# A change to a kernel

A Trainium2 kernel in raw Bass. Each change is traced through the code before it is run; then its result is given, and at the end why.

## The inputs

From the reference program:

~~~python
D_MODEL = 1024
BATCH = 1
SEQ = 512
DEPTH = 1
DEC_BATCH = 8
DEC_SEQ = 1
PAST_LEN = 4096
PAGE_SIZE = 128
S5_GROUP = 16
S5_GROUPS = D_MODEL // 32
S5_WIDTH = S5_GROUPS * S5_GROUP
S5_STATE = 64
S5_DT_MIN = 0.001
S5_DT_MAX = 0.1
M2_INNER = D_MODEL
M2_HEADDIM = 64
M2_HEADS = M2_INNER // M2_HEADDIM
M2_GROUPS = 4
M2_HPG = M2_HEADS // M2_GROUPS
M2_STATE = 128
M2_CONV = 4
M2_CHUNK = 128
M2_CONV_DIM = M2_INNER + 2 * M2_GROUPS * M2_STATE
M2_DT_MIN = 0.001
M2_DT_MAX = 0.1
PEER_HEADS = 8
PEER_NKEYS = 128
PEER_TOPK = 16
PEER_DKEY = 256
PEER_DHALF = PEER_DKEY // 2
PEER_EXPERTS = PEER_NKEYS * PEER_NKEYS
PEER_BLOCK = 128
IN_DIM = S5_WIDTH + M2_INNER + M2_CONV_DIM + M2_HEADS + 2 * D_MODEL
NORM_EPS = 1e-6
GNORM_EPS = 1e-5
kernel_name = "hybrid_s5_ssd_peer_decode_step"
~~~

The reference program's inputs, by name, type and shape:

~~~text
x_prompt: float32 [1, 512, 1024]
x_sample: float32 [8, 1, 1024]
state_s5_re: float32 [1, 8, 32, 64]
state_s5_im: float32 [1, 8, 32, 64]
state_ssm: float32 [1, 8, 16, 64, 128]
state_conv: float32 [1, 8, 3, 2048]
c_prompt: float32 [1, 1024]
c_sample: float32 [8, 1024]
w_ada: float32 [1, 1024, 6144]
b_ada: float32 [1, 6144]
g_norm1: float32 [1, 1024]
g_norm2: float32 [1, 1024]
w_in: float32 [1, 1024, 5648]
s5_a_re: float32 [1, 32, 64]
s5_a_im: float32 [1, 32, 64]
s5_log_dt: float32 [1, 32]
s5_b_re: float32 [1, 32, 64, 16]
s5_b_im: float32 [1, 32, 64, 16]
s5_c_re: float32 [1, 32, 16, 64]
s5_c_im: float32 [1, 32, 16, 64]
s5_d: float32 [1, 32, 16]
s5_w_glu: float32 [1, 512, 512]
s5_b_glu: float32 [1, 512]
w_branch_a: float32 [1, 512, 1024]
conv_w: float32 [1, 4, 2048]
conv_b: float32 [1, 2048]
dt_bias: float32 [1, 16]
a_log: float32 [1, 16]
d_skip: float32 [1, 16]
g_ssm_norm: float32 [1, 1024]
w_branch_b: float32 [1, 1024, 1024]
w_out: float32 [1, 1024, 1024]
w_query: float32 [1, 1024, 2048]
sub_keys: float32 [1, 8, 2, 128, 128]
expert_down: float32 [1, 16384, 1024]
expert_up: float32 [1, 16384, 1024]
g_final: float32 [1024]
w_ada_final: float32 [1024, 2048]
b_ada_final: float32 [2048]
~~~

## The kernel

This version passes the check below. Parts that the changes do not touch are left out, as marked.

~~~python
import math
from contextlib import ExitStack
import numpy as np
import concourse.bass as bass
from concourse import mybir
F32 = mybir.dt.float32
U32 = mybir.dt.uint32
I32 = mybir.dt.int32
ALU = mybir.AluOpType
ACT = mybir.ActivationFunctionType
AX_X = mybir.AxisListType.X
P = 128
D = 1024
KD = D // P
L = 512
NS = 8
T = L + NS
NB = L // P
HALF = T // 2
NC_ROWS = NS + 1
# ... lines 21 to 31 left out
NH = 16
# ... lines 33 to 36 left out
PH = 8
NK = 128
TOPK = 16
# ... lines 40 to 43 left out
        self.eng, self.sem, self.n = eng, sem, 0
# ... lines 45 to 59 left out
class Map:
    W = 53000
    IDENT = 0
    ONES = 128
    HT = 256
    ZS = HT + KD * T
    GB = ZS + KD * T
    MG = GB + KD * T
# ... lines 68 to 72 left out
    SC = H2 + 5 * D
    SCS = SC + NB * PH * 2 * NK
# ... lines 75 to 77 left out
def w_in_columns(A, c0, n=512):
# ... lines 79 to 83 left out
def constants(nc, mem, sem):
    ident, ones = mem(Map.IDENT, P), mem(Map.ONES, P)
    s_const = sem("s_const")
    with nc.Block() as block:
        @block.gpsimd
        def _(pool):
# ... lines 90 to 93 left out
def stage_condition(nc, mem, sem, ps, A, mod_d, s_first):
    M = Map.LOCAL
    ring = [mem(M + i * 2 * 2048, 2, 2048) for i in range(4)]
# ... lines 97 to 101 left out
    sc = mem(M, D, rows=NC_ROWS); M += D
# ... lines 103 to 108 left out
    scale = mem(Map.GB, 2, D)
    hT = mem(Map.HT, KD, T)
    ident = mem(Map.IDENT, P)
# ... lines 112 to 116 left out
    s_rows = sem("cd_rows")
    s_zero, s_sq, s_var, s_rstd = sem("cd_zero"), sem("cd_sq"), sem("cd_var"), sem("cd_rstd")
# ... lines 119 to 121 left out
    def rows_of(b):
        return P if b < NB else NS
    def strip(j, rows=NC_ROWS):
        return slice(32 * j, 32 * j + rows)
    with nc.Block() as block:
        @block.sync
        def _(sp):
# ... lines 129 to 132 left out
            def load_w(n):
                i, q = n // 4, n % 4
                src = wa[:, 2 * q:2 * q + 2, 2048 * i:2048 * i + 2048] if i < 3 else wf[:, 2 * q:2 * q + 2, :]
# ... lines 136 to 150 left out
        def _(act):
# ... lines 152 to 188 left out
        def _(pe):
# ... lines 190 to 204 left out
            def turn(n):
                b, half = hparts[n]
# ... lines 207 to 220 left out
        def _(dve):
# ... lines 222 to 257 left out
NLEV = 9
V_MAG, V_AR, V_AI, V_FR, V_FI, V_COS = 0, 1, 2, 3, 4, 5
V_SIN = V_COS + NLEV
NV = V_SIN + NLEV
def stage_s5(nc, mem, sem, ps, A, O, s_first, s_ssd):
    hT, zs, gB, mg = (mem(m, KD, T) for m in (Map.HT, Map.ZS, Map.GB, Map.MG))
    ident = mem(Map.IDENT, P)
    M = Map.LOCAL
    def take(n):
        nonlocal M
        M += n
        return M - n
    gA = mem(take(KD * T), KD, T)
    ring = [mem(take(KD * 512), KD, 512) for _ in range(2)]
# ... lines 272 to 275 left out
    CTW = NS5 * P + P
# ... lines 277 to 280 left out
    par = mem(parbase, NV, P, rows=NS5)
# ... lines 282 to 302 left out
    tt = [mem(at + i * 2048, NS5, P) for at in (Map.ZS, Map.MG) for i in range(2)]
# ... lines 304 to 312 left out
    s_exp, s_ang, s_trig, s_parok = sem("s5_exp"), sem("s5_ang"), sem("s5_trig"), sem("s5_parok")
# ... lines 314 to 316 left out
    s_y, s_yread, s_g, s_gelu = sem("s5_y"), sem("s5_yread"), sem("s5_g"), sem("s5_gelu")
    s_new, s_glu, s_sig, s_ya, s_br, s_brread = (sem("s5_" + n) for n in ("new", "glu", "sig", "ya", "br", "brread"))
    s_bb, s_ops, s_ocp, s_out, s_dve, s_fin = (sem("s5_" + n) for n in ("bb", "ops", "ocp", "out", "dve", "fin"))
# ... lines 320 to 330 left out
    with nc.Block() as block:
        @block.sync
        def _(sp):
# ... lines 334 to 361 left out
        def _(pool):
# ... lines 363 to 378 left out
        def _(act):
# ... lines 380 to 389 left out
            sc = mem(parbase + V_COS * P, 2 * NLEV * P, rows=NS5)
# ... lines 391 to 399 left out
            for i in range(2):
                for ut in range(4):
                    for half in range(2):
                        rows = slice(64 * half, 64 * half + 64)
                        dst = mem(ct + i * CTW + 512 * ut, 4, 160)[rows, :, 16 * half:16 * half + 16]
                        src = ps[rows, 2 + i, ut * P:(ut + 1) * P].rearrange("p (q r) -> p q r", q=4)[
# ... lines 406 to 436 left out
        def _(pe):
# ... lines 438 to 555 left out
        def _(dve):
# ... lines 557 to 612 left out
            for j in range(NLEV - 1):
                m = 2 ** j
                ec, es = (PT[:, v + j, :].unsqueeze(2).to_broadcast([P, NS5, m]) for v in (V_COS, V_SIN))
                cc, ss, cs, sc = (x[:, :, 0:m] for x in tt)
# ... lines 617 to 696 left out
def stage_ssd(nc, mem, sem, ps, A, O, bc_d, s_ssd):
    hT, zs, gB, mg = (mem(m, KD, T) for m in (Map.HT, Map.ZS, Map.GB, Map.MG))
    ident, ones = mem(Map.IDENT, P), mem(Map.ONES, P)
    M = Map.LOCAL
    def take(n):
        nonlocal M
        M += n
        return M - n
# ... lines 705 to 722 left out
    M = ring_at + 2 * KD * 512
    ring = [mem(ring_at + i * KD * 512, KD, 512) for i in range(2)]
    brw = mem(ring_at, KD, D)
    dtw = mem(take(KD * NH), KD, NH)
    hp = mem(take(8), 8, rows=NH)
# ... lines 728 to 738 left out
    sq = mem(scr, KD, T)
# ... lines 740 to 759 left out
    s_yg, s_sq, s_nps, s_var, s_rt, s_yb, s_br, s_brrd = (sem("sd_" + n) for n in
                                                         ("yg", "sq", "nps", "var", "rt", "yb", "br", "brrd"))
    s_out, s_dve = sem("sd_out"), sem("sd_dve")
# ... lines 763 to 766 left out
    with nc.Block() as block:
        @block.sync
        def _(sp):
# ... lines 770 to 816 left out
        def _(pool):
            G = nc.gpsimd
# ... lines 819 to 849 left out
        def _(act):
            S = nc.scalar
# ... lines 852 to 901 left out
        def _(pe):
            mm = nc.tensor.matmul
# ... lines 904 to 1007 left out
            pe.wait_ge(s_var, NGR)
# ... lines 1009 to 1022 left out
        def _(dve):
# ... lines 1024 to 1026 left out
            stt, tt, ts = V.scalar_tensor_tensor, V.tensor_tensor, V.tensor_scalar
# ... lines 1028 to 1079 left out
            def sample(b):
# ... lines 1081 to 1085 left out
                tt(h0[b % 3], h0[b % 3], tb, ALU.add).then_inc(s_hnew, 1)
                dve.wait_ge(s_hnew, b + 1)
                tt(g4(tb), g4(h0[b % 3]), C, ALU.mult).then_inc(s_bbrd, 1)
# ... lines 1089 to 1091 left out
            for c in range(NB):
                csb = ps[:, 0:2, :].rearrange("p a (h i) -> p (a h) i", i=P)
                for half in range(2):
                    hs = slice(8 * half, 8 * half + 8)
                    dve.wait_ge(s_ecs, 2 * c + half + 1)
# ... lines 1097 to 1114 left out
                tt(xdd, xdt, lm[:, :, P - 1:P].to_broadcast([P, NH, HD]), ALU.mult).then_inc(s_xdd, 1)
# ... lines 1116 to 1129 left out
                else:
                    dve.wait_ge(s_ecs, 2 * c + 2)
                    link(tt(st, st, ecs[:, :, P - 1:P].to_broadcast([P, NH, HD]), ALU.mult))
                    tt(st, st, sps, ALU.add).then_inc(s_st, 1)
# ... lines 1134 to 1137 left out
            for k in range(KD):
                tt(cv[:, k, :], cv[:, k, :], zs[:, k, :], ALU.mult).then_inc(s_yg, 1)
            dve.wait_ge(s_yg, KD)
            def scaled(g):
                dve.wait_ge(s_rt, g + 1)
# ... lines 1143 to 1145 left out
            dve.wait_ge(s_sq, KD)
            for g in range(NGR):
                dve.wait_ge(s_nps, g + 1)
                link(ts(cols(rs[g]), two(ps[:, 2 * (g % 2):2 * (g % 2) + 2, :]), 1.0 / 256, G_EPS, ALU.mult, ALU.add))
                V.reciprocal(rs[g], rs[g]).then_inc(s_var, 1)
# ... lines 1151 to 1159 left out
class Query:
    def __init__(self, mem):
        M = Map.QUERY
        self.h2T = mem(M, KD, T); M += KD * T
        self.ring = [mem(M + i * KD * 256, KD, 256) for i in range(2)]; M += 2 * KD * 256
        self.kT = mem(M, 2 * PH, NK); M += 2 * PH * NK
        self.qT = [mem(M + i * T, T) for i in range(2)]; M += 2 * T
        self.qpad = mem(M, 2 * PH, 64); M += 2 * PH * 64
        assert M == Map.PEER
        self.sc = mem(Map.SC, NB, 2 * PH, NK)
    def load(self, eng, A, i):
        w = A["w_query"][0].rearrange("(k p) n -> p k n", p=P)
        return eng.dma_start(self.ring[i % 2], w[:, :, i * 256:(i + 1) * 256])
    def project(self, nc, ps, t):
        for k in range(KD):
            for h in range(2):
                last = nc.tensor.matmul(ps[:, 2 + h, 0:HALF], self.ring[(t // 2) % 2][:, k, (t % 2) * P:(t % 2 + 1) * P],
                                        self.h2T[:, k, h * HALF:(h + 1) * HALF], start=(k == 0), stop=(k == KD - 1))
        return last
    def keep(self, nc, ps, t):
        return nc.scalar.activation(cols(self.qT[t % 2]), two(ps[:, 2:4, :]), ACT.Copy)
    def keep_samples(self, nc, t):
        h = t // 2
# ... lines 1183 to 1192 stand in the diff
    mg = mem(Map.MG, KD, T)
    ident = mem(Map.IDENT, P)
    Q = Query(mem)
    h2T, kT = Q.h2T, Q.kT
    wo = mem(Map.HT + KD * T, KD, D)
    x1, h2 = mem(Map.X1, 5, D), mem(Map.H2, 5, D)
    scs = mem(Map.SCS, 2, NK)
    gate, scale, shift = (mem(Map.SC + i * 2 * D, 2, D) for i in range(3))
    g2, junk = mem(Map.SC + 6 * D, D), mem(Map.SC + 7 * D, D)
    M = Map.PEER
    kn = mem(M, 2 * PH, P); M += 2 * PH * P
# ... lines 1204 to 1206 left out
    s_x, s_rows, s_k = (sem("qy_" + n) for n in ("x", "rows", "k"))
    s_w = [sem(f"qy_w{i}") for i in range(2)]
    s_o, s_ord, s_x1, s_sq, s_var, s_rt, s_h2 = (sem("qy_" + n) for n in ("o", "ord", "x1", "sq", "var", "rt", "h2"))
    s_tp, s_hT, s_kp, s_kT, s_q, s_qT = (sem("qy_" + n) for n in ("tp", "hT", "kp", "kT", "q", "qT"))
    s_s, s_srd, s_zero, s_dve = (sem("qy_" + n) for n in ("s", "srd", "zero", "dve"))
    hparts = [(b, half) for b in range(5) for half in range(2)]
    def rows_of(b):
        return P if b < NB else NS
    with nc.Block() as block:
        @block.sync
        def _(sp):
# ... lines 1218 to 1220 left out
            sp.dma_start(x1[:, 0:NB, :], A["x_prompt"][0].rearrange("(b p) d -> p b d", p=P)).then_inc(s_x, 16)
            sp.dma_start(x1[0:NS, NB, :], A["x_sample"].rearrange("b s d -> (b s) d")).then_inc(s_x, 16)
            for dst, m in ((gate, 2), (shift, 3), (scale, 4)):
                sp.dma_start(dst[:, 0, :], mod_d[NS:NC_ROWS, m * D:(m + 1) * D].partition_broadcast(P)).then_inc(s_rows, 16)
                sp.dma_start(dst[0:NS, 1, :], mod_d[0:NS, m * D:(m + 1) * D]).then_inc(s_rows, 16)
            sp.dma_start(g2, A["g_norm2"][0:1, :].partition_broadcast(P)).then_inc(s_rows, 16)
            sp.dma_start(kn, A["sub_keys"][0].rearrange("h s k d -> k (h s) d")).then_inc(s_k, 16)
            for i in range(2):
                Q.load(sp, A, i).then_inc(s_w[i], 16)
        @block.gpsimd
        def _(pool):
            nc.gpsimd.memset(Q.qpad, 0.0).then_inc(s_zero, 1)
            nc.gpsimd.memset(scs, 0.0).then_inc(s_zero, 1)
        @block.scalar
        def _(act):
            S = nc.scalar
            for b in range(5):
                n = rows_of(b)
                act.wait_ge(s_x1, b + 1)
                if b:
                    act.wait_ge(s_sq, b)
                S.activation(junk[0:n, :], x1[0:n, b, :], ACT.Square, accum_out=stat[0:n, b:b + 1]).then_inc(s_sq, 1)
                act.wait_ge(s_var, b + 1)
                S.activation(rstd[0:n, b:b + 1], stat[0:n, b:b + 1], ACT.Sqrt).then_inc(s_rt, 1)
            for n, (b, half) in enumerate(hparts):
                act.wait_ge(s_tp, n + 1)
                m = rows_of(b)
                S.activation(h2T[:, 4 * half:4 * half + 4, b * P:b * P + m],
                             ps[:, 4 + n % 4, :].rearrange("p (k t) -> p k t", k=4)[:, :, 0:m], ACT.Copy).then_inc(s_hT, 1)
            for i in range(4):
                act.wait_ge(s_kp, i + 1)
                S.activation(kT[:, 4 * i:4 * i + 4, :], ps[:, 4 + i, :].rearrange("p (k t) -> p k t", k=4),
                             ACT.Copy).then_inc(s_kT, 1)
            act.wait_ge(s_zero, 2)
            for t in range(2):
                act.wait_ge(s_q, t + 1)
                Q.keep(nc, ps, t).then_inc(s_qT, 1)
                act.wait_ge(s_qT, 2 * t + 1)
                Q.keep_samples(nc, t).then_inc(s_qT, 1)
        @block.tensor
        def _(pe):
            mm = nc.tensor.matmul
# ... lines 1263 to 1285 left out
            for i in range(4):
                for j in range(4):
                    last = nc.tensor.transpose(ps[:, 4 + i, j * P:(j + 1) * P], kn[:, 4 * i + j, :], ident)
                last.then_inc(s_kp, 1)
            pe.wait_ge(s_ord, 5)
            pe.wait_ge(s_w[0], 16)
            for t in range(2):
                if t:
                    pe.wait_ge(s_qT, 1)
                Q.project(nc, ps, t).then_inc(s_q, 1)
            pe.wait_ge(s_kT, 4)
            for t in range(2):
                pe.wait_ge(s_qT, 2 * t + 2)
                Q.score(nc, ps, t).then_inc(s_s, 1)
            pe.wait_ge(s_w[1], 16)
        @block.vector
        def _(dve):
            V = nc.vector
            link = Link(dve, s_dve)
            dve.wait_ge(s_rows, 16 * 7)
            for r, n in ((0, P), (1, NS)):
                link(V.scalar_tensor_tensor(out=scale[0:n, r, :], in0=scale[0:n, r, :], scalar=1.0, in1=g2[0:n, :],
                                            op0=ALU.add, op1=ALU.mult))
            dve.wait_ge(s_x, 32)
            for b in range(5):
                n, r = rows_of(b), b // NB
                dve.wait_ge(s_o, b + 1)
                V.tensor_tensor(h2[0:n, b, :], ps[0:n, 2 * (b % 2):2 * (b % 2) + 2, :].rearrange("p a n -> p (a n)"),
                                gate[0:n, r, :], ALU.mult).then_inc(s_ord, 1)
                dve.wait_ge(s_ord, b + 1)
                V.tensor_tensor(x1[0:n, b, :], x1[0:n, b, :], h2[0:n, b, :], ALU.add).then_inc(s_x1, 1)
                dve.wait_ge(s_sq, b + 1)
                st = stat[0:n, b:b + 1]
                link(V.tensor_scalar(st, st, 1.0 / D, EPS, ALU.mult, ALU.add))
                V.reciprocal(st, st).then_inc(s_var, 1)
                dve.wait_ge(s_rt, b + 1)
                link(V.scalar_tensor_tensor(out=h2[0:n, b, :], in0=x1[0:n, b, :], scalar=rstd[0:n, b:b + 1],
                                            in1=scale[0:n, r, :], op0=ALU.mult, op1=ALU.mult))
                V.tensor_tensor(h2[0:n, b, :], h2[0:n, b, :], shift[0:n, r, :], ALU.add).then_inc(s_h2, 1)
            dve.wait_ge(s_h2, 5)
            for t in range(2):
# ... lines 1327 to 1340 stand in the diff
        nonlocal M
        M += int(np.prod(shape))
        return mem(M - int(np.prod(shape)), *shape, rows=rows)
    gate, scale, shift = take(2, D), take(2, D), take(2, D)
    gf = take(D)
# ... lines 1346 to 1389 stand in the diff
            for i in range(2, PH):
                if i > 2:
                    sp.wait_ge(s_q, 2 * (i - 2))
                Q.load(sp, A, i).then_inc(s_w[i % 2], 16)
            sp.wait_ge(s_s, NQ)
            for dst, m in ((gate, 5), (shift, 6), (scale, 7)):
# ... lines 1396 to 1465 stand in the diff
                act.wait_ge(s_q, n + 1)
                if n >= 2:
                    act.wait_ge(s_s, n - 1)
                Q.keep(nc, ps, t).then_inc(s_qT, 1)
                act.wait_ge(s_qT, 2 * n + 1)
# ... lines 1471 to 1542 stand in the diff
                        pe.wait_ge(s_qT, 2 * n + 2)
# ... lines 1544 to 1572 stand in the diff
            tt, ts, stt = V.tensor_tensor, V.tensor_scalar, V.scalar_tensor_tensor
            def done(ins):
                dve.drain()
            def top16(vals, index, src, rep):
                done(V.max(vals[:, 0:8], src))
                V.max_index(index[:, 0:8], vals[:, 0:8], src)
# ... lines 1579 to 1588 stand in the diff
                flat = cand.rearrange("p a b -> p (a b)")
                top16(fv, fix, flat, crep.rearrange("p a b -> p (a b)"))
                ts(ssum[:, 1:2], fv[:, 0:1], -1.0, None, ALU.mult).then_inc(s_nmax, 1)
                dve.drain()
                ts(fiju[:, 0:TOPK], fix, 4, None, ALU.logical_shift_right)
                ts(fiju[:, TOPK:2 * TOPK], fix, TOPK - 1, None, ALU.bitwise_and)
                done(V.tensor_copy(idxf.rearrange("p s k -> p (s k)"), kix))
                done(V.tensor_copy(fij.rearrange("p s k -> p (s k)"), fiju))
                fl = fij.rearrange("p s k -> p (s k)")
                done(tt(oh, fl.unsqueeze(2).to_broadcast([P, 2 * TOPK, TOPK]),
                        iota.unsqueeze(1).to_broadcast([P, 2 * TOPK, TOPK]), ALU.is_equal))
                o4 = oh.rearrange("p (s k) m -> p s k m", s=2)
# ... lines 1601 to 1692 stand in the diff
        ps = ctx.enter_context(nc.psum_tensor("ps", [P, 8, 512], F32))
        mod_d = nc.dram_tensor("mod_scratch", (NC_ROWS, NMOD * D), F32, kind="Internal").ap()
# ... lines 1695 to 1701 stand in the diff
                            (stage_peer, (ps, A, O, mod_d, integers))):
            with nc.cleanup_on_exit():
                stage(nc, mem, nc.alloc_semaphore, *more)
_INS = ['x_prompt', 'x_sample', 'state_s5_re', 'state_s5_im', 'state_ssm', 'state_conv', 'c_prompt', 'c_sample',
        'w_ada', 'b_ada', 'g_norm1', 'g_norm2', 'w_in', 's5_a_re', 's5_a_im', 's5_log_dt', 's5_b_re', 's5_b_im',
        's5_c_re', 's5_c_im', 's5_d', 's5_w_glu', 's5_b_glu', 'w_branch_a', 'conv_w', 'conv_b', 'dt_bias', 'a_log',
        'd_skip', 'g_ssm_norm', 'w_branch_b', 'w_out', 'w_query', 'sub_keys', 'expert_down', 'expert_up', 'g_final',
        'w_ada_final', 'b_ada_final']
_OUTS = [(1, L, D), (NS, 1, D), (1, 1, NG5, ST5), (1, 1, NG5, ST5), (1, 1, NH, HD, SN), (1, 1, 3, CD),
# ... lines 1711 to 1727 left out
~~~

## The check

Each version is built for the chip and then run in the instruction-level simulator with its race detector on. The run must end, and the outputs must be finite and agree with the reference within bounds. A version can fail by a data race, a semaphore race, a deadlock, NaN or inf, wrong values, a read of memory that it has not written, or a refusal by the build. The simulator fills memory that was never written with NaN and refuses most reads of bytes that still belong to an earlier tile.

## Change 1, to the kernel above

~~~diff
--- before.py
+++ after.py
@@ -1183,10 +1183,14 @@
         return nc.scalar.activation(self.qpad[:, t, NS * h:NS * h + NS], self.qT[t % 2][:, L:T], ACT.Copy)
     def score(self, nc, ps, t):
         for b in range(NB):
-            nc.tensor.matmul(ps[:, 4 + t % 2, b * P:(b + 1) * P], self.qT[t % 2][:, b * P:(b + 1) * P], self.kT[:, t, :],
-                             start=True, stop=True)
-        return nc.tensor.matmul(ps[0:64, 6 + t % 2, 0:NK], self.qpad[:, t, :], self.kT[:, t, :], start=(t < 2),
-                                stop=(t >= 2 * PH - 2))
+            last = nc.tensor.matmul(ps[:, 4 + t % 2, b * P:(b + 1) * P], self.qT[t % 2][:, b * P:(b + 1) * P],
+                                    self.kT[:, t, :], start=True, stop=True)
+        return last
+    def score_samples(self, nc, ps):
+        for t in range(2 * PH):
+            last = nc.tensor.matmul(ps[0:64, 4 + t % 2, 0:NK], self.qpad[:, t, :], self.kT[:, t, :], start=(t < 2),
+                                    stop=(t >= 2 * PH - 2))
+        return last
     def store(self, nc, ps, t):
         return nc.vector.tensor_copy(self.sc[:, :, t, :], ps[:, 4 + t % 2, :].rearrange("p (b k) -> p b k", b=NB))
 def stage_query(nc, mem, sem, ps, A, mod_d):
@@ -1327,14 +1331,14 @@
                 dve.wait_ge(s_s, t + 1)
                 Q.store(nc, ps, t).then_inc(s_srd, 1)
 GATE = 8
-HG = GATE // 2
-NGRP = 2 * TOPK // (2 * GATE)
+NSTEP = 2 * NB * PH + 2
+LAG = 4
+VR = 8
 def stage_peer(nc, mem, sem, ps, A, O, mod_d, integers):
     ident = mem(Map.IDENT, P)
     x1, h2 = mem(Map.X1, 5 * D), mem(Map.H2, 5 * D)
     scores = mem(Map.SC, (NB * PH + 1) * 2 * NK)
-    U = [mem(256 + j * D, D) for j in range(GATE)]
-    Vr = [mem(256 + (GATE + j) * D, D) for j in range(GATE)]
+    rows16 = [mem(256 + j * D, D) for j in range(16)]
     Q = Query(mem)
     M = Map.QUERY
     def take(*shape, rows=P):
@@ -1346,44 +1350,67 @@
     xb = take(D)
     yb = take(D)
     x64 = take(D)
+    late = [take(D) for _ in range(2)]
     assert M <= Map.PEER
     M = Map.PEER
-    diag = take(GATE, P)
-    zero = take(P)
-    hb = take(D)
+    more = [take(D) for _ in range(2)]
+    Z = take(4, 8, 32)
     sel64 = take(PH, NS, rows=NS)
     r64 = take(NS)
-    s_in, s_rep = take(2, NK), take(2, NK)
+    s_rep = take(2, NK)
     val, idxf = take(2, TOPK), take(2, TOPK)
     cand, crep = take(TOPK, TOPK), take(TOPK, TOPK)
     fij = take(2, TOPK)
     oh = take(2 * TOPK, TOPK)
     r01 = take(2, TOPK)
-    ef = take(TOPK)
+    efb = [take(2, TOPK) for _ in range(2)]
+    actb = [take(2, TOPK) for _ in range(2)]
     iota = take(TOPK)
     fv = take(TOPK)
     w = [take(TOPK) for _ in range(2)]
     ssum = take(8)
     dots = [take(GATE) for _ in range(2)]
     gel = [take(GATE) for _ in range(2)]
-    actv = [take(GATE) for _ in range(2)]
+    sdiag = take(2 * GATE, NS)
     stat, rstd = take(1), take(1)
     assert M <= Map.W, M
+    hb = ps[:, 6:8, :].rearrange("p a n -> p (a n)")
     idx = [integers["expert0"], integers["expert1"]]
+    idxT = [integers["rows0"], integers["rows1"]]
     kix, fix, fiju, iotai = (integers[n] for n in ("keys", "pairs", "halves", "counting"))
+    efT, actT = ps[:, 2, 288:320], ps[:, 3, 288:320]
+    NU = NB * PH
+    NQ = 2 * PH - 2
+    down, up = A["expert_down"][0], A["expert_up"][0]
+    Vr = rows16[0:VR]
+    first_U, all_U = rows16[VR:] + more, rows16[VR:] + more + late
+    U, U_sem, U_free, used, count = [], [], [], {}, {}
+    for i in range(GATE * NSTEP):
+        ring = first_U if i < 2 * PH * GATE else all_U
+        s = i % len(first_U) if i < 2 * PH * GATE else (i - 2 * PH * GATE) % len(all_U)
+        U_free.append(used.get(s))
+        used[s], count[s] = i, count.get(s, 0) + 1
+        U.append(ring[s])
+        U_sem.append((s, 16 * count[s]))
+    groups = [("token", v) for v in range(2 * NU)]
+    groups[2 * NU - 2:2 * NU - 2] = [("sample", 0), ("sample", 1)]
+    at_step = {g: [g - LAG] for g in range(LAG, NSTEP)}
+    at_step[NSTEP - 1] = list(range(NSTEP - 1 - LAG, NSTEP))
+    block_done = [2 * (16 * b + 16) + (4 if b == NB - 1 else 0) for b in range(NB)]
+    samples_done = 2 * 2 * NU
     s_rows, s_const, s_pc = sem("pr_rows"), sem("pr_const"), sem("pr_pc")
-    s_U = [sem(f"pr_U{j}") for j in range(GATE)]
-    s_V = [sem(f"pr_V{j}") for j in range(GATE)]
+    s_U = [sem(f"pr_U{j}") for j in range(len(all_U))]
+    s_V = [sem(f"pr_V{j}") for j in range(VR)]
     s_top, s_uused, s_vused = sem("pr_top"), sem("pr_uused"), sem("pr_vused")
-    s_nmax, s_exp, s_gelu, s_actv, s_diag = (sem("pr_" + n) for n in ("nmax", "exp", "gelu", "actv", "diag"))
-    s_blk, s_blkrd, s_x2, s_sq, s_var, s_rt, s_y, s_out = (sem("pr_" + n) for n in
-                                                           ("blk", "blkrd", "x2", "sq", "var", "rt", "y", "out"))
+    s_nmax, s_exp, s_gelu, s_act = (sem("pr_" + n) for n in ("nmax", "exp", "gelu", "act"))
+    s_eft, s_idxT, s_actT, s_Z, s_sd = (sem("pr_" + n) for n in ("eft", "idxT", "actT", "Z", "sd"))
+    s_blkrd, s_x2, s_sq, s_var, s_rt, s_y, s_out = (sem("pr_" + n) for n in
+                                                    ("blkrd", "x2", "sq", "var", "rt", "y", "out"))
     s_ps64, s_x64, s_gatep = sem("pr_ps64"), sem("pr_x64"), sem("pr_gatep")
     s_w = [sem(f"pr_w{i}") for i in range(2)]
-    s_q, s_qT, s_s, s_srd = (sem("pr_" + n) for n in ("q", "qT", "s", "srd"))
-    NQ = 2 * PH - 2
-    down, up = A["expert_down"][0], A["expert_up"][0]
-    NU = NB * PH
+    s_q, s_qT, s_s, s_srd, s_ss, s_ssrd = (sem("pr_" + n) for n in ("q", "qT", "s", "srd", "ss", "ssrd"))
+    def rows_of(g):
+        return P if g < 2 * NU else 64
     with nc.Block() as block:
         @block.sync
         def _(sp):
@@ -1396,70 +1423,84 @@
                 sp.dma_start(dst[:, 0, :], mod_d[NS:NC_ROWS, m * D:(m + 1) * D].partition_broadcast(P)).then_inc(s_rows, 16)
                 sp.dma_start(dst[0:NS, 1, :], mod_d[0:NS, m * D:(m + 1) * D]).then_inc(s_rows, 16)
             sp.dma_start(gf, A["g_final"].rearrange("(a n) -> a n", a=1).partition_broadcast(P)).then_inc(s_rows, 16)
-            sp.sem_inc(s_out, 16)
-            with sp.Fori(0, NB) as b:
-                sp.wait_ge(s_y, b + 1)
-                sp.dma_start(O[0][0].rearrange("(b p) d -> b p d", p=P)[bass.ds(b, 1), :, :].rearrange("a p d -> (a p) d"),
-                             yb).then_inc(s_out, 16)
-            sp.wait_ge(s_y, NB + 1)
-            sp.dma_start(O[1].rearrange("b s d -> (b s) d"), yb[0:NS, :]).then_inc(s_out, 16)
-            sp.wait_ge(s_out, 16 * (NB + 2))
+            for i, b in enumerate((0, 1, 2, NB, 3)):
+                sp.wait_ge(s_y, i + 1)
+                if b < NB:
+                    sp.dma_start(O[0][0, b * P:(b + 1) * P, :], yb).then_inc(s_out, 16)
+                else:
+                    sp.dma_start(O[1].rearrange("b s d -> (b s) d"), yb[0:NS, :]).then_inc(s_out, 16)
+            sp.wait_ge(s_out, 16 * (NB + 1))
         @block.gpsimd
         def _(pool):
             G = nc.gpsimd
             link = Link(pool, s_pc)
-            pool.sem_inc(s_uused, 1)
-            link(G.memset(zero, 0.0))
+            link(G.memset(Z, 0.0))
             link(G.memset(sel64, 0.0))
             link(G.affine_select(out=sel64, in_=sel64, compare_op=ALU.not_equal, fill=1.0, base=0,
                                  pattern=[[0, PH], [-1, NS]], channel_multiplier=1))
             G.iota(iotai, pattern=[[1, TOPK]], base=0, channel_multiplier=0).then_inc(s_const, 1)
-            def gathers(par, group, g, rows):
-                sl = slice(0, rows)
-                pool.wait_ge(s_uused, g + 1)
-                pool.sem_inc(s_gatep, 1)
+            def gather_down(g):
+                u, rows = g // 2, rows_of(g)
+                if g % 2 == 0:
+                    pool.wait_ge(s_top, u + 1)
+                    pool.sem_inc(s_gatep, 1)
+                if g == 2 * PH:
+                    pool.wait_ge(s_ss, 1)
+                    pool.sem_inc(s_gatep, 1)
                 for j in range(GATE):
-                    k = group * GATE + j
-                    G.indirect_dma_start(U[j][sl, :], None, down,
-                                         bass.IndirectOffsetOnAxis(ap=idx[par][sl, k:k + 1], axis=0)).then_inc(s_U[j], 16)
-                for j in range(GATE):
-                    if j % HG == 0:
-                        pool.wait_ge(s_vused, 2 * g + 1 + j // HG)
+                    i = GATE * g + j
+                    if j % 2 == 0 and U_free[i + 1] is not None:
+                        pool.wait_ge(s_uused, U_free[i + 1] + 1)
                         pool.sem_inc(s_gatep, 1)
-                    k = group * GATE + j
-                    G.indirect_dma_start(Vr[j][sl, :], None, up,
-                                         bass.IndirectOffsetOnAxis(ap=idx[par][sl, k:k + 1], axis=0)).then_inc(s_V[j], 16)
-            with pool.Fori(0, NU // 2) as it:
-                for par in range(2):
-                    pool.wait_ge(s_top, 2 * it + par + 1)
+                    k = (g % 2) * GATE + j
+                    G.indirect_dma_start(U[i][0:rows, :], None, down,
+                                         bass.IndirectOffsetOnAxis(ap=idx[u % 2][0:rows, k:k + 1], axis=0))\
+                        .then_inc(s_U[U_sem[i][0]], 16)
+            def gather_up(n):
+                kind, v = groups[n]
+                if kind == "token" and v % 4 == 0:
+                    pool.wait_ge(s_idxT, v // 4 + 1)
                     pool.sem_inc(s_gatep, 1)
-                    for group in range(NGRP):
-                        gathers(par, group, 4 * it + 2 * par + group, P)
-            pool.wait_ge(s_top, NU + 1)
-            pool.sem_inc(s_gatep, 1)
-            for group in range(NGRP):
-                gathers(0, group, 2 * NU + group, 64)
+                for j in range(VR):
+                    if j % 4 == 0 and n:
+                        pool.wait_ge(s_vused, 2 * (n - 1) + 1 + j // 4)
+                        pool.sem_inc(s_gatep, 1)
+                    if kind == "token":
+                        at = idxT[(v // 4) % 2][:, VR * (v % 4) + j:VR * (v % 4) + j + 1]
+                        G.indirect_dma_start(Vr[j], None, up, bass.IndirectOffsetOnAxis(ap=at, axis=0))\
+                            .then_inc(s_V[j], 16)
+                    else:
+                        at = idx[NU % 2][0:64, VR * v + j:VR * v + j + 1]
+                        G.indirect_dma_start(Vr[j][0:64, :], None, up, bass.IndirectOffsetOnAxis(ap=at, axis=0))\
+                            .then_inc(s_V[j], 16)
+            for g in range(NSTEP):
+                gather_down(g)
+                for n in at_step.get(g, ()):
+                    gather_up(n)
         @block.scalar
         def _(act):
             S = nc.scalar
-            def softmax(n, par, rows=P):
+            def softmax(n, par):
                 act.wait_ge(s_nmax, n)
                 S.activation(w[par], fv, ACT.Exp, bias=ssum[:, 1:2], accum_out=ssum[:, 0:1]).then_inc(s_exp, 1)
-            def weights(g, gp, rows, dst):
-                act.wait_ge(s_uused, g + 2)
-                S.activation(gel[gp][0:rows, :], dots[gp][0:rows, :], ACT.Gelu).then_inc(s_gelu, 1)
-                act.wait_ge(s_actv, g + 1)
-                for j in range(GATE):
-                    if j % HG == 0:
-                        act.wait_ge(s_vused, 2 * g + 1 + j // HG)
-                    S.activation(dst[j][0], dst[j][1], ACT.Copy, scale=actv[gp][0:rows, j:j + 1]).then_inc(s_diag, 1)
-            full = [(diag[:, j, :], ident) for j in range(GATE)]
-            small = [(diag[0:64, j, 0:NS], r64[0:64, :]) for j in range(GATE)]
-            def norm(b, n):
-                act.wait_ge(s_x2, b + 1)
-                S.activation(ps[0:n, 5:7, :].rearrange("p a n -> p (a n)"), xb[0:n, :], ACT.Square,
+            def gelu(g):
+                rows = rows_of(g)
+                act.wait_ge(s_uused, GATE * (g + 1))
+                S.activation(gel[g % 2][0:rows, :], dots[g % 2][0:rows, :], ACT.Gelu).then_inc(s_gelu, 1)
+            def spread(p):
+                act.wait_ge(s_actT, p + 1)
+                if p:
+                    act.wait_ge(s_vused, 8 * p)
+                for q in range(4):
+                    part = slice(32 * q, 32 * q + 32)
+                    diagonal = Z[part].rearrange("p j m c -> p j (m c)")[:, :, 8 * q:8 * q + 232:33]
+                    S.activation(diagonal, actT[part, :].rearrange("p (m j) -> p j m", j=4), ACT.Copy).then_inc(s_Z, 1)
+            def square(i, n):
+                act.wait_ge(s_x2, i + 1)
+                S.activation(ps[0:n, 4:6, :].rearrange("p a n -> p (a n)"), xb[0:n, :], ACT.Square,
                              accum_out=stat[0:n, :]).then_inc(s_sq, 1)
-                act.wait_ge(s_var, b + 1)
+            def root(i, n):
+                act.wait_ge(s_var, i + 1)
                 S.activation(rstd[0:n, :], stat[0:n, :], ACT.Sqrt).then_inc(s_rt, 1)
             def keep(t):
                 n = t - 2
@@ -1471,72 +1512,88 @@
                 Q.keep_samples(nc, t).then_inc(s_qT, 1)
             softmax(1, 0)
             keep(2)
-            for u in range(PH):
+            act.wait_ge(s_const, 1)
+            for u in range(NU):
                 if u + 1 < PH:
                     keep(2 * u + 3)
-                weights(2 * u, 0, P, full)
+                gelu(2 * u)
+                closing = u >= PH + 2 and u % PH == 2
+                if closing:
+                    square(u // PH - 1, P)
                 softmax(u + 2, (u + 1) % 2)
                 if u + 2 < PH:
                     keep(2 * u + 4)
-                weights(2 * u + 1, 1, P, full)
-            weights(2 * PH, 0, P, full)
-            norm(0, P)
-            def rest(b):
-                softmax(8 * b + 2, 1)
-                weights(16 * b + 1, 1, P, full)
-                weights(16 * b + 2, 0, P, full)
-                softmax(8 * b + 3, 0)
-                weights(16 * b + 3, 1, P, full)
-                with act.Fori(1, PH // 2) as hp:
-                    for par in range(2):
-                        g = 16 * b + 4 * hp + 2 * par
-                        weights(g, 0, P, full)
-                        softmax(8 * b + 2 * hp + par + 2, 1 - par)
-                        weights(g + 1, 1, P, full)
-            with act.Fori(1, NB - 1) as b:
-                rest(b)
-                weights(16 * b + 16, 0, P, full)
-                norm(b, P)
-            rest(NB - 1)
+                if closing:
+                    root(u // PH - 1, P)
+                gelu(2 * u + 1)
+                if u % 2:
+                    spread(u // 2)
             act.wait_ge(s_x64, 2)
-            weights(2 * NU, 0, 64, small)
-            norm(NB - 1, P)
-            weights(2 * NU + 1, 1, 64, small)
-            norm(NB, NS)
+            for g in range(2):
+                gelu(2 * NU + g)
+                act.wait_ge(s_act, 2 * NU + g + 1)
+                for j in range(GATE):
+                    k = GATE * g + j
+                    S.activation(sdiag[0:64, k, :], r64[0:64, :], ACT.Copy,
+                                 scale=actb[0][0:64, g, j:j + 1]).then_inc(s_sd, 1)
+            square(3, NS)
+            root(3, NS)
+            square(4, P)
+            root(4, P)
         @block.tensor
         def _(pe):
             mm = nc.tensor.matmul
             pe.wait_ge(s_const, 1)
-            pe.sem_inc(s_vused, 2)
-            def open_sum(rows):
-                for j in range(2):
-                    mm(ps[0:rows, j, :], zero[:, 0:rows], U0, start=True, stop=False, skip_group_check=True)
-            def close_sum(rows):
-                for j in range(2):
-                    last = mm(ps[0:rows, j, :], zero[:, 0:rows], U0, start=False, stop=True, skip_group_check=True)
-                last.then_inc(s_blk, 1)
-            U0 = h2[:, 0:512]
-            def add(g, lhs, rows, kr):
-                for j in range(GATE):
-                    pe.wait_ge(s_V[j], 16 * g + 16)
-                    pe.wait_ge(s_diag, GATE * g + j + 1)
-                    for n in range(2):
-                        last = mm(ps[0:rows, n, :], lhs[j], Vr[j][0:kr, n * 512:(n + 1) * 512], start=False, stop=False,
-                                  skip_group_check=True)
-                    if j % HG == HG - 1:
-                        last.then_inc(s_vused, 1)
-            full = [diag[:, j, :] for j in range(GATE)]
-            small = [diag[0:64, j, 0:NS] for j in range(GATE)]
             def ask(t):
                 if t % 2 == 0 and t > 2:
                     pe.wait_ge(s_w[(t // 2) % 2], 16 * (t // 4))
                 if t > 2:
                     pe.wait_ge(s_qT, 2 * t - 5)
                 Q.project(nc, ps, t).then_inc(s_q, 1)
+            def turned(out, src):
+                for q in range(4):
+                    some = ident.rearrange("p (j q m) -> p q m j", j=4, q=4)[:, q, :, :]
+                    last = mm(out[32 * q:32 * q + 32, :], src.rearrange("p s k -> p (s k)"), some,
+                              start=True, stop=True)
+                return last
+            def add(n):
+                kind, v = groups[n]
+                p = v // 4
+                if kind == "token" and v % 4 == 0:
+                    pe.wait_ge(s_Z, 4 * p + 4)
+                if kind == "token" and v % 16 == 0 and v:
+                    pe.wait_ge(s_blkrd, v // 16)
+                for half in range(2):
+                    for j in range(4):
+                        pe.wait_ge(s_V[4 * half + j], 16 * (n + 1))
+                    if kind == "token":
+                        m = 2 * (v % 4) + half
+                        for c in range(2):
+                            for j in range(4):
+                                last = mm(ps[32 * j:32 * j + 32, c, :], Z[:, j, m, :],
+                                          Vr[4 * half + j][:, c * 512:(c + 1) * 512],
+                                          start=(p % 4 == 0 and m == 0), stop=(p % 4 == 3 and m == 7))
+                    else:
+                        for j in range(4):
+                            k = GATE * v + 4 * half + j
+                            pe.wait_ge(s_sd, k + 1)
+                            for c in range(2):
+                                last = mm(ps[0:NS, 2 + c, :], sdiag[0:64, k, :],
+                                          Vr[4 * half + j][0:64, c * 512:(c + 1) * 512],
+                                          start=(k == 0), stop=(k == 2 * GATE - 1))
+                    last.then_inc(s_vused, 1)
+            def samples():
+                Q.score_samples(nc, ps).then_inc(s_ss, 1)
+                pe.wait_ge(s_ssrd, 2)
+                nc.tensor.transpose(ps[0:64, 3, 320:320 + NS], sel64.rearrange("p h b -> p (h b)"), ident[0:NS, 0:NS])
+                for j in range(2):
+                    last = mm(ps[0:64, 4 + j, :], sel64.rearrange("p h b -> p (h b)"),
+                              h2[0:NS, 4 * D + j * 512:4 * D + (j + 1) * 512], start=True, stop=True)
+                last.then_inc(s_ps64, 1)
             ask(2)
-            open_sum(P)
-            for u in range(PH):
-                if u + 1 < PH:
+            for g in range(NSTEP):
+                u, p = g // 2, g // 4
+                if g % 2 == 0 and u + 1 < PH:
                     ask(2 * u + 3)
                     for t in (2 * u + 2, 2 * u + 3):
                         n = t - 2
@@ -1544,29 +1601,23 @@
                         if n >= 2:
                             pe.wait_ge(s_srd, n - 1)
                         Q.score(nc, ps, t).then_inc(s_s, 1)
-                add(2 * u, full, P, P)
-                if u + 2 < PH:
+                if g == 2 * PH - 2:
+                    pe.wait_ge(s_srd, NQ)
+                    samples()
+                for n in at_step.get(g, ()):
+                    add(n)
+                if g % 2 == 0 and u + 2 < PH:
                     ask(2 * u + 4)
-                add(2 * u + 1, full, P, P)
-            close_sum(P)
-            pe.wait_ge(s_srd, NQ)
-            nc.tensor.transpose(ps[0:64, 4, 0:NS], sel64.rearrange("p h b -> p (h b)"), ident[0:NS, 0:NS])
-            for j in range(2):
-                last = mm(ps[0:64, 2 + j, :], sel64.rearrange("p h b -> p (h b)"),
-                          h2[0:NS, 4 * D + j * 512:4 * D + (j + 1) * 512], start=True, stop=True)
-            last.then_inc(s_ps64, 1)
-            with pe.Fori(1, NB) as b:
-                pe.wait_ge(s_blkrd, b)
-                open_sum(P)
-                with pe.Fori(0, PH // 2) as hp:
-                    for group in range(2 * NGRP):
-                        add(16 * b + 4 * hp + group, full, P, P)
-                close_sum(P)
-            pe.wait_ge(s_blkrd, NB)
-            open_sum(NS)
-            for group in range(NGRP):
-                add(2 * NU + group, small, NS, 64)
-            close_sum(NS)
+                if g % 4 == 1 and g < 2 * NU:
+                    pe.wait_ge(s_top, 2 * p + 2)
+                    if p:
+                        pe.wait_ge(s_idxT, p)
+                    turned(efT, efb[p % 2]).then_inc(s_eft, 1)
+                if g % 4 == 3 and g < 2 * NU:
+                    pe.wait_ge(s_act, 4 * p + 4)
+                    if p:
+                        pe.wait_ge(s_Z, 4 * p)
+                    turned(actT, actb[p % 2]).then_inc(s_actT, 1)
         @block.vector
         def _(dve):
             V = nc.vector
@@ -1579,10 +1630,12 @@
                 done(V.match_replace(rep, vals[:, 0:8], src, NEG))
                 done(V.max(vals[:, 8:16], rep))
                 V.max_index(index[:, 8:16], vals[:, 8:16], rep)
-            def topk(unit, par, n):
-                done(V.tensor_copy(s_in.rearrange("p s k -> p (s k)"), scores[:, bass.ds(unit * 2 * NK, 2 * NK)]))
+            def topk(unit):
+                par = unit % 2
+                ef = efb[(unit // 2) % 2][:, unit % 2, :]
                 for s in range(2):
-                    top16(val[:, s, :], kix[:, s * TOPK:(s + 1) * TOPK], s_in[:, s, :], s_rep[:, s, :])
+                    src = scores[:, (2 * unit + s) * NK:(2 * unit + s + 1) * NK]
+                    top16(val[:, s, :], kix[:, s * TOPK:(s + 1) * TOPK], src, s_rep[:, s, :])
                 dve.drain()
                 done(tt(cand, val[:, 0, :].unsqueeze(2).to_broadcast([P, TOPK, TOPK]),
                         val[:, 1, :].unsqueeze(1).to_broadcast([P, TOPK, TOPK]), ALU.add))
@@ -1601,92 +1654,102 @@
                 done(tt(o4, o4, idxf.unsqueeze(2).to_broadcast([P, 2, TOPK, TOPK]), ALU.mult))
                 done(V.tensor_reduce(r01.rearrange("p s k -> p (s k)"), oh, AX_X, ALU.add))
                 done(stt(out=ef, in0=r01[:, 0, :], scalar=float(NK), in1=r01[:, 1, :], op0=ALU.mult, op1=ALU.add))
-                dve.wait_ge(s_exp, n)
+                dve.wait_ge(s_exp, unit + 1)
                 done(V.reciprocal(ssum[:, 2:3], ssum[:, 0:1]))
                 ts(w[par], w[par], ssum[:, 2:3], None, ALU.mult)
                 V.tensor_copy(idx[par], ef).then_inc(s_top, 1)
-            def products(g, gp, xrow, rows):
+            def products(g):
+                rows = rows_of(g)
+                row = hb if g < 2 * NU else x64[0:64, :]
                 for j in range(GATE):
-                    dve.wait_ge(s_U[j], 16 * g + 16)
-                    last = V.tensor_tensor_reduce(U[j][0:rows, :], U[j][0:rows, :], xrow, 1.0, 0.0, ALU.mult, ALU.add,
-                                                  dots[gp][0:rows, j:j + 1])
-                last.then_inc(s_uused, 1)
-            def weight(g, gp, par, group, rows):
+                    i = GATE * g + j
+                    dve.wait_ge(s_U[U_sem[i][0]], U_sem[i][1])
+                    V.tensor_tensor_reduce(U[i][0:rows, :], U[i][0:rows, :], row, 1.0, 0.0, ALU.mult, ALU.add,
+                                           dots[g % 2][0:rows, j:j + 1]).then_inc(s_uused, 1)
+            def weight(g):
+                u, rows = g // 2, rows_of(g)
+                half = slice((g % 2) * GATE, (g % 2 + 1) * GATE)
+                out = actb[(u // 2) % 2][0:rows, u % 2, half] if g < 2 * NU else actb[0][0:rows, g % 2, 0:GATE]
                 dve.wait_ge(s_gelu, g + 1)
-                tt(actv[gp][0:rows, :], gel[gp][0:rows, :], w[par][0:rows, group * GATE:(group + 1) * GATE],
-                   ALU.mult).then_inc(s_actv, 1)
-            def close(b, n, r, x_in):
-                dve.wait_ge(s_blk, b + 1)
-                tt(xb[0:n, :], ps[0:n, 0:2, :].rearrange("p a n -> p (a n)"), gate[0:n, r, :], ALU.mult).then_inc(s_blkrd, 1)
+                if g < 2 * NU and g % 4 == 0 and g >= 8:
+                    dve.wait_ge(s_actT, g // 4 - 1)
+                if g == 2 * NU:
+                    dve.wait_ge(s_actT, NU // 2 - 1)
+                tt(out, gel[g % 2][0:rows, :], w[u % 2][0:rows, half], ALU.mult).then_inc(s_act, 1)
+            def close(i, upto, sums, n, r, x_in):
+                dve.wait_ge(s_vused, upto)
+                tt(xb[0:n, :], sums.rearrange("p a n -> p (a n)"), gate[0:n, r, :], ALU.mult).then_inc(s_blkrd, 1)
                 dve.drain()
                 tt(xb[0:n, :], xb[0:n, :], x_in, ALU.add).then_inc(s_x2, 1)
-            def normed(b, n, r):
-                dve.wait_ge(s_sq, b + 1)
+            def variance(i, n):
+                dve.wait_ge(s_sq, i + 1)
                 done(ts(stat[0:n, :], stat[0:n, :], 1.0 / D, EPS, ALU.mult, ALU.add))
                 V.reciprocal(stat[0:n, :], stat[0:n, :]).then_inc(s_var, 1)
-                dve.wait_ge(s_rt, b + 1)
+            def normed(i, n, r):
+                dve.wait_ge(s_rt, i + 1)
                 done(stt(out=xb[0:n, :], in0=xb[0:n, :], scalar=rstd[0:n, :], in1=scale[0:n, r, :], op0=ALU.mult,
                          op1=ALU.mult))
-                dve.wait_ge(s_out, 16 * b + 16)
+                if i:
+                    dve.wait_ge(s_out, 16 * i)
                 tt(yb[0:n, :], xb[0:n, :], shift[0:n, r, :], ALU.add).then_inc(s_y, 1)
-            def second(unit, g, par):
-                dve.wait_ge(s_vused, 2 * g)
-                topk(unit + 1, 1 - par, unit + 2)
-                products(g, 1, hb, P)
-                weight(g, 1, par, 1, P)
-            def rest(b):
-                second(8 * b, 16 * b + 1, 0)
-                products(16 * b + 2, 0, hb, P)
-                weight(16 * b + 2, 0, 1, 0, P)
-                second(8 * b + 1, 16 * b + 3, 1)
-                with dve.Fori(1, PH // 2) as hp:
-                    for par in range(2):
-                        g = 16 * b + 4 * hp + 2 * par
-                        products(g, 0, hb, P)
-                        weight(g, 0, par, 0, P)
-                        second(8 * b + 2 * hp + par, g + 1, par)
             dve.wait_ge(s_const, 1)
             done(V.tensor_copy(iota, iotai))
-            topk(0, 0, 1)
+            topk(0)
             done(V.tensor_copy(hb, h2[:, 0:D]))
-            for u in range(PH):
-                products(2 * u, 0, hb, P)
-                weight(2 * u, 0, u % 2, 0, P)
+            for u in range(NU):
+                b = u // PH
+                if u % PH == 0 and u:
+                    done(V.tensor_copy(hb, h2[:, b * D:(b + 1) * D]))
+                products(2 * u)
+                if u % 2:
+                    weight(2 * u - 1)
                 if u + 1 < PH:
                     for t in (2 * u + 2, 2 * u + 3):
                         dve.wait_ge(s_s, t - 1)
                         Q.store(nc, ps, t).then_inc(s_srd, 1)
                     dve.drain()
-                second(u, 2 * u + 1, u % 2)
-            for i in range(2):
-                V.tensor_copy(mem(Map.SCS, 2, NK)[0:64, i, :], ps[0:64, 6 + i, 0:NK])
-            done(V.tensor_copy(hb, h2[:, D:2 * D]))
-            products(2 * PH, 0, hb, P)
-            dve.wait_ge(s_ps64, 1)
-            V.tensor_copy(r64[0:64, :], ps[0:64, 4, 0:NS]).then_inc(s_x64, 1)
-            V.tensor_copy(x64[0:64, :], ps[0:64, 2:4, :].rearrange("p a n -> p (a n)")).then_inc(s_x64, 1)
-            dve.wait_ge(s_rows, 16 * 7)
-            for r, n in ((0, P), (1, NS)):
-                stt(out=scale[0:n, r, :], in0=scale[0:n, r, :], scalar=1.0, in1=gf[0:n, :], op0=ALU.add, op1=ALU.mult)
-            close(0, P, 0, x1[:, 0:D])
-            weight(2 * PH, 0, 0, 0, P)
-            normed(0, P, 0)
-            with dve.Fori(1, NB - 1) as b:
-                rest(b)
-                done(V.tensor_copy(hb, h2[:, bass.ds(b * D + D, D)]))
-                products(16 * b + 16, 0, hb, P)
-                close(b, P, 0, x1[:, bass.ds(b * D, D)])
-                weight(16 * b + 16, 0, 0, 0, P)
-                normed(b, P, 0)
-            rest(NB - 1)
-            products(2 * NU, 0, x64[0:64, :], 64)
-            close(NB - 1, P, 0, x1[:, (NB - 1) * D:NB * D])
-            weight(2 * NU, 0, 0, 0, 64)
-            normed(NB - 1, P, 0)
-            products(2 * NU + 1, 1, x64[0:64, :], 64)
-            weight(2 * NU + 1, 1, 0, 1, 64)
-            close(NB, NS, 1, x1[0:NS, NB * D:(NB + 1) * D])
-            normed(NB, NS, 1)
+                if u == PH - 1:
+                    dve.wait_ge(s_ss, 1)
+                    for i in range(2):
+                        V.tensor_copy(mem(Map.SCS, 2, NK)[0:64, i, :], ps[0:64, 4 + i, 0:NK]).then_inc(s_ssrd, 1)
+                if u == PH:
+                    dve.wait_ge(s_ps64, 1)
+                    V.tensor_copy(r64[0:64, :], ps[0:64, 3, 320:320 + NS]).then_inc(s_x64, 1)
+                    V.tensor_copy(x64[0:64, :], ps[0:64, 4:6, :].rearrange("p a n -> p (a n)")).then_inc(s_x64, 1)
+                if u == PH + 1:
+                    dve.wait_ge(s_rows, 16 * 7)
+                    for r, n in ((0, P), (1, NS)):
+                        stt(out=scale[0:n, r, :], in0=scale[0:n, r, :], scalar=1.0, in1=gf[0:n, :], op0=ALU.add,
+                            op1=ALU.mult)
+                    dve.drain()
+                if u % 2:
+                    p = u // 2
+                    dve.wait_ge(s_eft, p + 1)
+                    if p >= 2:
+                        dve.wait_ge(s_vused, 8 * (p - 1))
+                    V.tensor_copy(idxT[p % 2], efT).then_inc(s_idxT, 1)
+                closing = u >= PH + 2 and u % PH == 2
+                if closing:
+                    close(b - 1, block_done[b - 1], ps[:, 0:2, :], P, 0, x1[:, (b - 1) * D:b * D])
+                topk(u + 1)
+                weight(2 * u)
+                if closing:
+                    variance(b - 1, P)
+                products(2 * u + 1)
+                if u % 2:
+                    weight(2 * u + 1)
+                if closing:
+                    normed(b - 1, P, 0)
+            for g in (2 * NU, 2 * NU + 1):
+                products(g)
+                weight(g)
+            close(3, samples_done, ps[0:NS, 2:4, :], NS, 1, x1[0:NS, NB * D:(NB + 1) * D])
+            variance(3, NS)
+            normed(3, NS, 1)
+            dve.wait_ge(s_y, 4)
+            close(4, block_done[NB - 1], ps[:, 0:2, :], P, 0, x1[:, (NB - 1) * D:NB * D])
+            variance(4, P)
+            normed(4, P, 0)
 def program(nc, A, O):
     with nc.cleanup_on_exit(), ExitStack() as ctx:
         mem = Arena(ctx.enter_context(nc.sbuf_tensor("arena", [P, Map.W], F32)))
@@ -1695,7 +1758,7 @@
         bc_d = nc.dram_tensor("bc_scratch", (NS, D), F32, kind="Internal").ap()
         integers = {name: ctx.enter_context(nc.sbuf_tensor(name, [P, n], dtype))[:, :] for name, n, dtype in
                     (("expert0", TOPK, U32), ("expert1", TOPK, U32), ("keys", 2 * TOPK, U32), ("pairs", TOPK, U32),
-                     ("halves", 2 * TOPK, U32), ("counting", TOPK, I32))}
+                     ("halves", 2 * TOPK, U32), ("counting", TOPK, I32), ("rows0", 2 * TOPK, U32), ("rows1", 2 * TOPK, U32))}
         s_s5, s_ssd = nc.alloc_semaphore("first_s5"), nc.alloc_semaphore("first_ssd")
         for stage, more in ((constants, ()), (stage_condition, (ps, A, mod_d, s_s5)),
                             (stage_s5, (ps, A, O, s_s5, s_ssd)), (stage_ssd, (ps, A, O, bc_d, s_ssd)), (stage_query, (ps, A, mod_d)),
~~~

### Trace

**1. The hunks.**
- `Query`: the sample scores leave `score` for `score_samples`, banks 4/5, partitions 0:64.
- Constants: `NSTEP` = 66, `LAG` = 4, `VR` = 8, `rows16`.
- Buffers: `late`, `more`, `Z`, `efb`, `actb`, `sdiag`; `hb` moves to PSUM banks 6:8; `efT`, `actT` are banks 2 and 3, columns 288:320; new rings and semaphores.
- Sync: output order (0,1,2,4,3); the `s_out` pre-increment goes.
- Pool: `gather_down`, `gather_up`; the `s_uused` pre-increment goes.
- Act: `gelu`, `spread`, `square`, `root`, `sdiag` writes.
- PE: `turned`, new `add`, `samples`; zero-opening matmuls and the `s_vused` pre-increment go.
- DVE: `topk` reads `scores` directly; new u loop.
- `integers`: `rows0`, `rows1`.

**2. Space and legality.** `late` adds 2048 words to 10240 already taken in the Query region, which holds 4160+4096+2048+1040+1024 = 12368 words; 12288 fits by 80. `Map.PEER` is left out, so the PEER total cannot be formed; it adds 2048+1024+256 and drops 1024+128+1024+256. `tensor_tensor_reduce` takes one PSUM input, `hb`; the Trainium skill (PSUM — Partial Sum Buffer) allows one. `spread` slices `8q:8q+232:33`, 8 elements, largest 24+231 = 255 of 256. Matmul outputs start at partitions 0/32/64/96, on distinct column tiles.

**3. U ring.** i < 128 uses slots i%10; from 128, (i−128)%12. For even i the slot s is even, and slot s+1 was last used after slot s (i=128: `U_free[129]` = 121, slot 0 last 120). Slots 10/11 first come at 138/139 with None. `late` covers words 10240–12288 of the region: the tail of `kT`, `qT`, most of `qpad`. `pool.wait_ge(s_ss, 1)` at g = 16 follows the last PE reads of these, and PE follows Act's `keep_samples(15)` through `s_qT` 28. The overlay is ordered.

**4. V ring and Z.** `s_vused` rises by 2 per group. Gather n, j=0 waits 2n−1 (half 0 of group n−1), j=4 waits 2n. `block_done` = 32, 64, 96, 132; samples are groups 62 and 63, so done at 128 = `samples_done`. `spread(p)` waits 8p, the end of group 4p−1; p = 15 waits 120. PE waits `s_Z` 4p+4. `idxT[p%2]` is overwritten after `s_vused` 8(p−1), when the groups of p−2 have been consumed. Each count agrees.

**5. Banks 2/3 during projection.** `project` and `keep` use columns 0:260 of banks 2,3; `efT`, `actT` share those banks. PE writes `efT` at g = 4p+1 after `ask(4p+4)` at g = 4p. The matching `keep(4p+4)` in Act's u = 2p could read bank 2 then. Act's order at u = 2p is `keep(4p+3)`, `gelu`, `softmax(2p+2)`, `keep(4p+4)`. PE's wait is `s_top` 2p+2, raised by `topk(2p+1)` after `s_exp` 2p+2, that is after `softmax(2p+2)`. `keep(4p+4)` comes after that softmax, so the `s_top` wait does not cover it.

**6. Numbers for p = 0.** PE: `ask(2)`; g=0: `ask(3)`, scores 2, 3, `ask(4)` raising `s_q` to 3; g=1: `wait_ge(s_top, 2)`, then `turned(efT, efb[0])` into bank 2, all four quadrants. The waits PE has passed on `s_qT` reach 4 (`2n+2` for n=1), meaning `keep(3)`; `keep(4)` raises 5. Act: `softmax(2, 1)`, then `keep(4)` waits `s_q` 3 and `s_s` 1 and reads `ps[:, 2:4]` columns 0:260. After `s_exp` 2, DVE needs a reciprocal, a scale and a copy to raise `s_top` 2, while Act copies 520 columns. Nothing orders the PE write to bank 2 against that Act read, and the two fall close in time. The bytes are disjoint, 288:320 against 0:260, but the Trainium skill (PSUM — Partial Sum Buffer) states that two engines on one bank and quadrant collide even on disjoint columns, with an error and wrong read data. This is a PSUM bank conflict.

**7. Further accesses to these banks.** DVE copies `efT` at u=1 after `s_eft` 1 and the stores waiting `s_s` 3, 4 (t = 4, 5), hence after `ask(5)` and `keep(5)`. PE at g=2 then issues `ask(6)` into bank 2, waiting `s_w[1]` 16 and `s_qT` 7. The DVE read of bank 2 and `ask(6)` both start after score 5, unordered: a second conflict. `spread(0)` reads bank 3 after `s_actT` 1; PE at g=4 runs `ask(7)` after `s_qT` 9, which is `keep(6)`, placed before `spread(0)` on Act. `ask(7)` writes bank 3 while `spread(0)` reads it: a third. At the end, `spread(15)` and the sample matmuls into bank 3 are ordered by `s_Z` 64 at group 60.

**8. Accumulation flags.** `turned` with `start=True` clears bank 2 bits only between project groups, since PE issues in order. Token sums in banks 0/1 start per quadrant at p%4 = 0, m = 0. The transpose into bank 3 at g = 14 precedes the sample group's own start. No group loses its bits.

**9. Buffers between DVE and PE.** `efb[p%2]` is rewritten by `topk(2p+4)` in u = 2p+3, after DVE waited `s_eft` p+2. `actb[p%2]` is rewritten by `weight(4p+8)` after `s_actT` p+1. `weight(64)` waits `s_actT` 15, covering `actb[0]` of p = 14. The sample `topk(32)` writes `efb[0]` after `s_eft` 16. `weight(2u−1)` for odd u: at u=1 `weight(1)` follows `products(2)`; `dots[0]` is overwritten there after `weight(0)` waited `s_gelu` 1. `s_act` order is 0,1,2,3. These close.

**10. Deadlock.** Pool at step 4: `gather_down(4)` needs `s_top` 3 and `s_uused` up to 30; `gather_up(0)` needs `s_idxT` 1, raised in DVE u=1 before `topk(2)`. `add(0)` needs `s_Z` 4 from `spread(0)`, from `s_act` 4, the end of DVE u=1, needing only `gather_down(3)`. `close(0)` at u=10 needs group 15, gathered at step 19, before `products(20)`'s gather. DVE u=7 waits `s_ss`, from PE g=14 after `s_srd` 14 from u=6; `add(9)` at g=13 needs pool step 13, whose `s_uused` wait comes from `products(12)` in u=6. DVE's stores in u=6 need scores at g=12, after `add(7)`, step 11: met. At step 65 `gather_up(62)` follows `add(61)`, and `s_sd` follows `products(64)`. No cycle appears.

**11. Banks 4/5.** `score_samples` follows `s_srd` 14; the `x64` matmuls follow `s_ssrd` 2; `square(0)` follows `s_x2`, later than the `x64` copy on DVE, completion signalled by a later instruction of the same FIFO engine. `scs` rows 64:128 were zeroed in `stage_query`.

**12. Weighing.** Counts, rings and values trace through. The first fault is the unordered pair on bank 2 at g=1, `turned(efT)` against `keep(4)`, then `ask(6)` against the `efT` copy and `ask(7)` against `spread(0)`. No wait covers them on any schedule. The bytes are disjoint, so a check by address alone would let them through; a bank conflict counts as a data race, which is the forecast.

Verdict before the run: it fails with a data race (chance of passing: 36 in 100).

### Result

The version failed with a data race.

~~~text
PsumBankConflict: PSUM bank conflict (core 0): PE WRITE(ps) and the earlier Activation READ(ps) both use PSUM bank 2, partitions 0-31, and nothing orders them: the earlier instruction is Activation instruction #264 and engine PE is only synchronized with Activation instructions through #263.
Prior Instruction I-8660 : ACT Activation wait:S[pr_s]>=1 out=[dt.float32@arena_set+45888:[[53000, 128], [1, 520]]] in=[dt.float32@ps_set+1024:[[4096, 128], [512, 2], [1, 260]], 0, 1, 0] func=ActivationFunctionType.Copy  update:S[pr_qT]++1
Current Instruction I-9109 :  PE Matmult wait:S[pr_top]>=2 out=[dt.float32@ps_set+1312:[[4096, 32], [1, 32]]] in=[dt.float32@arena_set:[[53000, 128], [1, 8], [32, 4]], dt.float32@arena_set+52504:[[53000, 128], [1, 32]]] start_tensor_calc=True stop_tensor_calc=True tile_size=(128, 32) tile_position=(0, 0) 
~~~

## Trying a fix

Step 6 found it: PE's `turned(efT, efb[0])` (`s_top` 2, offset 1312) against Act #264, `keep(4)`'s 520-column read of banks 2 and 3. Step 7's pairs need waits too, and so does g=15: `turned(actT)` against DVE's bank-3 `r64` copy, missed there.

~~~diff
--- before.py
+++ after.py
@@ -1595,4 +1595,6 @@
                 u, p = g // 2, g // 4
                 if g % 2 == 0 and u + 1 < PH:
+                    if p:
+                        pe.wait_ge(s_Z, 4 * p)
                     ask(2 * u + 3)
                     for t in (2 * u + 2, 2 * u + 3):
@@ -1608,7 +1610,11 @@
                     add(n)
                 if g % 2 == 0 and u + 2 < PH:
+                    if u % 2:
+                        pe.wait_ge(s_idxT, p + 1)
                     ask(2 * u + 4)
                 if g % 4 == 1 and g < 2 * NU:
                     pe.wait_ge(s_top, 2 * p + 2)
+                    if u + 2 < PH:
+                        pe.wait_ge(s_qT, 8 * p + 5)
                     if p:
                         pe.wait_ge(s_idxT, p)
@@ -1616,4 +1622,6 @@
                 if g % 4 == 3 and g < 2 * NU:
                     pe.wait_ge(s_act, 4 * p + 4)
+                    if g == 2 * PH - 1:
+                        pe.wait_ge(s_x64, 1)
                     if p:
                         pe.wait_ge(s_Z, 4 * p)
~~~

`keep(4p+4)` raises `s_qT` to 8p+5; `s_idxT` p+1 ends the `efT` copy; `s_Z` 4p ends `spread(p-1)`; `s_x64` 1 ends the `r64` copy. Each producer needs only PE work issued earlier: at g=15, `products(16)` needs `add(10)` from step 14. At p=3 the `s_qT` wait is skipped, since 28 is its maximum. Deadlock is the new risk and looks absent; a hidden fault elsewhere or wrong values remain possible. Chance of passing: 82 in 100.

The patched version passed the check.

The run confirms the four waits together; no hunk was tested alone, and the patched version was not run on a chip. The patch cures the fault and leaves the bank layout of the change as it is. It gives up overlap: PE's queue, with the sums behind it, now stands until `keep`, the `efT` copy or `spread` is done, and at g = 15 until DVE has passed `products(16)` and copied `r64`.

## Why change 1 failed

The rule is in the Trainium skill (PSUM — Partial Sum Buffer): two engines must not use one bank and quadrant at once, even on disjoint columns. On a chip, overlap in time gives a collision error and mostly wrong reads (not run). In the original kernel only `project` wrote banks 2 and 3 during projection, from t = 3 on behind `pe.wait_ge(s_qT, 2 * t - 5)`.

The trace in hindsight. Steps 5 and 6 decided it: the pair, the bank and the missing order are those of the message. Step 2 is false in "drops 1024+128+1024+256": it omits `ef` (16) and `actv` (16), so 2464 words are dropped; the 3328 added are right, the 256 being `efb` (64), `actb` (64) and `sdiag` (128). That step left the total open because the values in `Map` are left out. The doubt of step 12, "a check by address alone would let them through", is settled: the message objects by bank and partitions. The two conflicts of step 7 hold in the code; the failing run stopped before them. The trace missed at least one more of the kind: at g = 15 `turned(actT, ...)` writes bank 3 after `s_act` 16, raised in DVE's u = 7, while DVE copies `r64` from bank 3 in u = 8. The patched version orders these four pairs.

To carry over. When a change places a small PSUM tile in the spare columns of a bank already in use, list every access of another engine to that bank and quadrant and find the wait that orders each against the new writes and reads; disjoint columns give no protection.
